# A change to a kernel

A Trainium2 kernel in raw Bass. Each change is traced through the code before it is run; then its result is given, and at the end why.

## The inputs

From the reference program:

~~~python
D_MODEL = 1024
BATCH = 1
SEQ = 256
DEPTH = 1
HEAD_DIM = 64
N_HEADS_MOBA = 8
N_HEADS_RWKV = 8
W_MOBA = N_HEADS_MOBA * HEAD_DIM
W_RWKV = N_HEADS_RWKV * HEAD_DIM
MOBA_BLOCK = 256
MOBA_TOPK = 3
Q_CHUNK = 32
NUM_BUCKETS = 32
MAX_DISTANCE = 1024
D_FF = 2816
DECAY_LORA = 64
AAA_LORA = 64
GATE_LORA = 160
RMS_EPS = 1e-6
GN_EPS = HEAD_DIM * 1e-5
IN_COLS = 3 * W_MOBA + 3 * W_RWKV + 2 * D_MODEL
kernel_name = "hybrid_moba_rwkv7_macaron"
_drawn_inputs = setup_inputs
def setup_inputs(seed: int = 0) -> dict:
    key = jax.random.key(seed)
    ks = iter(jax.random.split(key, 48))
    L, D = DEPTH, D_MODEL
    nrm = lambda shape, s: s * jax.random.normal(next(ks), shape, jnp.float32)
    uni = lambda shape, lo, hi: jax.random.uniform(next(ks), shape, jnp.float32, lo, hi)
    return {
        "x": jax.random.normal(next(ks), (BATCH, SEQ, D), jnp.float32),
        "rel_bias": nrm((NUM_BUCKETS, N_HEADS_MOBA), 0.1),
        "norm_ffn1": 1.0 + nrm((L, D), 0.05),
        "ffn1_gate": _dense(next(ks), (L, D, D_FF), D),
        "ffn1_up": _dense(next(ks), (L, D, D_FF), D),
        "ffn1_down": _dense(next(ks), (L, D_FF, D), D_FF),
        "norm_mix": 1.0 + nrm((L, D), 0.05),
        "w_in": _dense(next(ks), (L, D, IN_COLS), D),
        "mix_rkv": uni((L, 3, W_RWKV), 0.0, 1.0),
        "mix_wag": uni((L, 3, D), 0.0, 1.0),
        "w_lora_a": _dense(next(ks), (L, D, DECAY_LORA), D),
        "w_lora_b": _dense(next(ks), (L, DECAY_LORA, W_RWKV), DECAY_LORA, 0.1),
        "w0": uni((L, W_RWKV), -6.5, -1.5),
        "a_lora_a": _dense(next(ks), (L, D, AAA_LORA), D),
        "a_lora_b": _dense(next(ks), (L, AAA_LORA, W_RWKV), AAA_LORA, 0.1),
        "a0": nrm((L, W_RWKV), 0.1),
        "g_lora_a": _dense(next(ks), (L, D, GATE_LORA), D),
        "g_lora_b": _dense(next(ks), (L, GATE_LORA, W_RWKV), GATE_LORA),
        "k_k": 0.85 + nrm((L, W_RWKV), 0.05),
        "k_a": 1.0 + nrm((L, W_RWKV), 0.05),
        "r_k": nrm((L, N_HEADS_RWKV, HEAD_DIM), 0.1),
        "ln_x_w": 1.0 + nrm((L, W_RWKV), 0.05),
        "ln_x_b": nrm((L, W_RWKV), 0.02),
        "proj_a": _dense(next(ks), (L, W_MOBA, D), W_MOBA),
        "proj_b": _dense(next(ks), (L, W_RWKV, D), W_RWKV),
        "w_out": _dense(next(ks), (L, D, D), D),
        "norm_ffn2": 1.0 + nrm((L, D), 0.05),
        "ffn2_gate": _dense(next(ks), (L, D, D_FF), D),
        "ffn2_up": _dense(next(ks), (L, D, D_FF), D),
        "ffn2_down": _dense(next(ks), (L, D_FF, D), D_FF),
        "norm_final": 1.0 + nrm((D,), 0.05),
    }
def setup_inputs(seed=0):
    import zlib
    import numpy as np
    out = dict(_drawn_inputs(seed))
    spreads = {}
    factors = {'rel_bias': 6.669,
     'w_lora_a': 8.0,
     'w_lora_b': 8.0,
     'a_lora_a': 4.762,
     'a_lora_b': 4.783,
     'a0': 4.563,
     'k_k': 5.559,
     'k_a': 3.994,
     'ln_x_w': 4.118,
     'ln_x_b': 8.0,
     'norm_ffn2': 2.935}
    for name, (base, spread) in spreads.items():
        noise = np.random.default_rng([zlib.crc32(name.encode()), seed]).standard_normal(out[name].shape)
        drawn = base * np.exp(spread * noise) if base else spread * noise
        out[name] = __import__('jax').numpy.asarray(drawn.astype(out[name].dtype))
    for name, factor in factors.items():
        out[name] = (out[name] * factor).astype(out[name].dtype)
    return out
~~~

## The kernel

This version passes the check below. Parts that the changes do not touch are left out, as marked.

~~~python
from contextlib import ExitStack
import concourse.bass as bass
from concourse import mybir
import numpy as np
F32 = mybir.dt.float32
F32R = mybir.dt.float32r
ALU = mybir.AluOpType
ACT = mybir.ActivationFunctionType
P = 128
T = 256
D = 1024
KD = D // P
FF = 2816
FT = FF // P
W = 256
H = 8
HD = 64
WM = H * HD
HT = WM // P
C = 64
NCH = T // C
# ... lines 22 to 34 left out
N_GATE = N_V + WM // W
N_PROJ = N_GATE + 2 * D // W
# ... lines 37 to 41 left out
for _name, _cols in (("norm_ffn1", KD), ("norm_mix", KD), ("norm_ffn2", KD), ("norm_final", KD),
                     ("mix_wag", 3 * KD), ("mix_rkv", 3 * HT), ("w0", HT), ("a0", HT), ("k_k", HT),
# ... lines 44 to 53 stand in the diff
def shape_constants():
# ... lines 55 to 73 stand in the diff
    exact = NB // 2
    large = exact + (np.log(np.maximum(n, exact).astype(np.float32) / np.float32(exact))
                     / np.float32(np.log(MAXD / exact)) * np.float32(NB - exact)).astype(np.int32)
    bucket = np.where(n < exact, n, np.minimum(large, NB - 1))
# ... lines 78 to 89 left out
z_done a_done g_done sig_w a_ready g_ready decay_ready scan_inputs
dve_chain kk_sq_in kk_sq kk_ss kk_norm kk_inv kk_spread kk_scaled rkk_ready rkk_sum rk_wide rk_spread bonus_done
# ... lines 92 to 101 stand in the diff
def trunk(nc, A, consts, out):
    bias_dram = nc.dram_tensor("bias_rows", (H, 384), F32, kind="Internal").ap()
    with ExitStack() as ctx:
        def sb(name, shape, dt=F32, scope=ctx):
# ... lines 106 to 112 stand in the diff
        x = sb("x", [P, KD, T])
        cst = sb("cst", [P, C_ALL])
# ... lines 115 to 117 left out
        rstd = sb("rstd", [P, T + 2])
        bias_sb = sb("bias_sb", [H, 384])
# ... lines 120 to 125 stand in the diff
            return vec[:, VECS[name][0] + i:VECS[name][0] + i + 1]
        with ExitStack() as sc:
# ... lines 128 to 138 left out
        with ExitStack() as mix:
            def mb(name, shape, dt=F32, scope=mix):
                return sb(name, shape, dt, scope)
# ... lines 142 to 149 left out
            aa = mb("aa", [P, HT, T])
            AR = mb("AR", [P, 2, HT, T])
            kt = mb("kt", [P, HT, T])
# ... lines 153 to 158 left out
            dpc = one[:, :, 0:C]
# ... lines 160 to 186 left out
            with ExitStack() as sc:
# ... lines 188 to 191 left out
                stat = mb("stat", [P, H, 8], scope=sc)
            with ExitStack() as sc:
# ... lines 194 to 210 stand in the diff
                pa = mb("pa", [P, 2, 2, T], scope=sc)
                mg = mb("mg", [P, KD, T], scope=sc)
# ... lines 213 to 219 stand in the diff
                  A["ffn2_gate"][0].rearrange("(c p) f -> p c f", p=P)]
# ... lines 221 to 230 left out
        def vector_rows(engine, name, signal):
            (at, cols), src = VECS[name], A[name]
            flat = {1: "d -> d", 2: "l d -> (l d)", 3: "l a d -> (l a d)"}[len(src.shape)]
            src = (src if len(src.shape) == 1 else src.rearrange(flat)).rearrange("(c p) -> c p", p=P)
            engine.dma_start(vec_rows[at:at + cols, :], src).then_inc(signal, 16)
        block = ctx.enter_context(nc.Block())
        @block.sync
        def _(sp):
# ... lines 239 to 247 left out
            for f, base, down in FFN:
# ... lines 249 to 264 left out
                if f == 0:
# ... lines 266 to 276 left out
                    with sp.Fori(0, D // W // 2) as i:
                        for s in range(2):
                            cols = bass.ds(i * (2 * W) + s * W, W)
# ... lines 280 to 296 left out
        def _(pool):
            def squares(q, signal, first, step, pairs=4):
                for c in range(pairs):
                    pool.wait_ge(signal, first + c * step)
                    pair = x[:, 2 * c:2 * c + 2]
# ... lines 302 to 331 left out
            def mixed(which, dst, signal):
# ... lines 333 to 336 left out
                nc.gpsimd.tensor_tensor(dst, dst, h_m[:, :, 1:T + 1], ALU.add).then_inc(signal, 1)
            mixed(0, xa0, sg["xw_ready"])
            pool.wait_ge(sg["tw_done"], 1)
            mixed(2, xa0, sg["xg_ready"])
# ... lines 341 to 346 stand in the diff
        def _(act):
            def hi(n, half, slot, kts=KD):
# ... lines 349 to 351 left out
                nc.scalar.activation(whi[slot][:, 0:kts], raw[slot][:, 0:kts], ACT.Copy).then_inc(sg["hi_ready"], 1)
            def hi_at(n, kts=KD):
                hi(n, landings(n), n % 2, kts)
            def rms_root(q, cols=slice(0, T + 2)):
                act.wait_ge(sg["mean_sq"], q + 1)
                nc.scalar.activation(rstd[:, cols], bank[4][:, cols], ACT.Sqrt,
                                     bias=cst[:, C_EPS:C_EPS + 1]).then_inc(sg["rms_ready"], 1)
# ... lines 359 to 435 left out
            for c in range(6, 20):
# ... lines 437 to 455 left out
                if c in (10, 11):
                    act.wait_ge(sg["bias_flip"], c - 9)
                    for q in range(2 * (c - 10), 2 * (c - 10) + 2):
                        nc.scalar.activation(bias[:, 2 * q:2 * q + 2],
                                             bank[4 + q % 2][:].rearrange("p (h t) -> p h t", h=2),
                                             ACT.Copy).then_inc(sg["bias_ready"], 1)
                if c >= 11:
                    attend(c - 11)
            for q in range(4):
# ... lines 465 to 468 left out
                dst = AX[:, 0, :, 0:HD] if arr is None else arr[:, 0].rearrange("p (h n) -> p h n", n=HD)
                nc.scalar.activation(dst, bank[0][:].rearrange("p (h n) -> p h n", n=HD),
                                     ACT.Copy).then_inc(sg["vt_ready"], 1)
            def norm_square(J):
                ts = slice(J * P, (J + 1) * P)
                act.wait_ge(sg["gdiff"], J + 1)
# ... lines 475 to 517 stand in the diff
            def hi_half(c, half):
                if half == 0:
                    act.wait_ge(w_landed[c % 2], 16 * landings(N_PROJ + c))
                    act.wait_ge(sg["proj_a"], c - 1)
                else:
                    act.wait_ge(sg["multiplied"], N_PROJ + c - 1)
                ks_ = slice(half * HT, (half + 1) * HT)
                nc.scalar.activation(whi[c % 2][:, ks_], raw[c % 2][:, ks_],
                                     ACT.Copy).then_inc(sg["hi_ready"] if half else sg["pa_hi"], 1)
# ... lines 527 to 554 left out
        def _(dve):
            chain = [0]
            def link(ins):
                chain[0] += 1
                ins.then_inc(sg["dve_chain"], 1)
                dve.wait_ge(sg["dve_chain"], chain[0])
            def lo(n, slot, kts=KD):
                dve.wait_ge(sg["hi_ready"], n + 1)
                nc.vector.tensor_tensor(wlo[slot][:, 0:kts], raw[slot][:, 0:kts],
                                        whi[slot][:, 0:kts].bitcast(F32), ALU.subtract).then_inc(sg["lo_ready"], 1)
# ... lines 565 to 798 left out
            for q in range(4):
# ... lines 800 to 803 left out
                dve.wait_ge(sg["vt_done"], 2 * q + 2)
# ... lines 805 to 811 stand in the diff
                nc.vector.tensor_tensor(yy[:, :, ts], yy[:, :, ts],
                                        bank[NORM_BANKS[J][0]][:].rearrange("p (j t) -> p j t", j=HT),
# ... lines 814 to 822 stand in the diff
                link(nc.vector.tensor_tensor(yy[:, :, ts], yy[:, :, ts],
                                             bank[NORM_BANKS[J][0]][:].rearrange("p (j t) -> p j t", j=HT), ALU.mult))
                dve.wait_ge(sg["bonus_done"], 3)
                for j in range(HT):
                    last = nc.vector.scalar_tensor_tensor(out=yy[:, j, ts], in0=yy[:, j, ts], scalar=v("ln_x_w", j),
                                                          in1=k[:, j, ts], op0=ALU.mult, op1=ALU.add)
                link(last)
# ... lines 830 to 901 stand in the diff
                    norm_apply(1)
                dve.wait_ge(sg["yb_hi"], J + 1)
                ts = slice(J * P, (J + 1) * P)
                nc.vector.tensor_tensor(yblo[:, :, ts], kt[:, :, ts], ybhi[:, :, ts].bitcast(F32),
                                        ALU.subtract).then_inc(sg["yb_lo"], 1)
            dve.wait_ge(sg["gate_sigmoid"], 8)
            def gated_a(c):
                dve.wait_ge(sg["proj_a"], c + 1)
                link(nc.vector.tensor_tensor(pa[:, c % 2], gates[:, 2 * c:2 * c + 2], bank2(2 * (c % 2)), ALU.mult))
            def lo_half(c, half):
                if half == 0:
                    dve.wait_ge(sg["pa_hi"], c - 1)
                else:
                    dve.wait_ge(sg["hi_ready"], N_PROJ + c + 1)
# ... lines 916 to 958 left out
        def _(pe):
            mm = nc.tensor.matmul
            def part(dst, lhsT, rhs, start=False):
                return mm(dst, lhsT, rhs, start=start, stop=True, skip_group_check=True)
# ... lines 963 to 1091 left out
            for j in range(HT):
                dst = bank[4 + j // 2][:, (j % 2) * T:(j % 2 + 1) * T]
# ... lines 1094 to 1098 left out
            def attend(i):
                if i < H:
                    j, bs = i // 2, slice(64 * (i % 2), 64 * (i % 2) + 64)
# ... lines 1102 to 1118 left out
                if i >= 2:
                    h = i - 2
                    j, bs = h // 2, slice(64 * (h % 2), 64 * (h % 2) + 64)
# ... lines 1122 to 1130 left out
            for c in range(10, 12):
                pe.wait_ge(sg["lo_ready"], N_RKV + c + 1)
                pe.wait_ge(sg["mix_taken"], c - 1)
                for j in range(2):
                    ts = slice(j * P, (j + 1) * P)
                    dst = bank[c % 2][:, j * T:(j + 1) * T]
# ... lines 1137 to 1157 left out
            for q in range(4):
                if q == 1:
                    attend(9)
                for J in range(2):
                    if q:
                        pe.wait_ge((sg["vt_ready"], sg["tok_ready"])[J], q)
                    else:
                        pe.wait_ge(sg["mix_taken"], 20)
                    for j in range(HT):
                        src = (vv[:, j], AR[:, 0, j], bc[:, j], kc[:, j])[q]
# ... lines 1168 to 1174 stand in the diff
                pe.wait_ge(sg["gsq"], J + 1)
                for j in range(HT):
                    last = part(bank[NORM_BANKS[J][1]][:, 2 * j:2 * j + 2], tmp[:, j, J * P:(J + 1) * P],
                                mat("head_mean")[:, 0:P:HD], j == 0)
                last.then_inc(sg["gvar"], 1)
            def norm_spread(J):
                pe.wait_ge(sg["gscale"], J + 1)
                for j in range(HT):
# ... lines 1183 to 1293 stand in the diff
                    pe.wait_ge(sg["lo_ready"], N_PROJ + c + 1)
                if m == 0 and c >= 2:
                    pe.wait_ge(sg["pa_lo"], c - 1)
                    pe.wait_ge(sg["merged"], c - 1)
                s = c % 2
                for j in range(HT):
                    last = three(bank[2 * s][:, m * T:(m + 1) * T], s, j, slice(m * P, (m + 1) * P),
# ... lines 1301 to 1312 stand in the diff
                s = c % 2
                if c >= 2:
                    proj_a(c, 0)
                    proj_a(c, 1)
                    pe.wait_ge(sg["lo_ready"], N_PROJ + c + 1)
# ... lines 1318 to 1362 left out
~~~

## The check

Each version is built for the chip and then run in the instruction-level simulator with its race detector on. The run must end, and the outputs must be finite and agree with the reference within bounds. A version can fail by a data race, a semaphore race, a deadlock, NaN or inf, wrong values, a read of memory that it has not written, or a refusal by the build. The simulator fills memory that was never written with NaN and refuses most reads of bytes that still belong to an earlier tile.

## Change 1, to the kernel above

~~~diff
--- before.py
+++ after.py
@@ -44,10 +44,11 @@
                      ("k_a", HT), ("r_k", HT), ("ln_x_w", HT), ("ln_x_b", HT)):
     VECS[_name] = (sum(c for _, c in VECS.values()), _cols)
 NVEC = sum(c for _, c in VECS.values())
-CONSTS = ("ident", "flip", "mean_d", "head_sum", "head_mean", "low_a", "low_r", "g2", "lev2", "lev4",
-          "lev8", "lev16", "lev32")
+CONSTS = ("ident", "flip", "mean_d", "head_sum", "head_mean")
 CCOL = {name: i * P for i, name in enumerate(CONSTS)}
-C_SUI, C_EPS = len(CONSTS) * P, len(CONSTS) * P + HD
+CHUNK = ("sui", "low_a", "low_r", "g2", "lev2", "lev4", "lev8", "lev16", "lev32")
+KCOL = {name: len(CONSTS) * P + i * C for i, name in enumerate(CHUNK)}
+C_SUI, C_EPS = KCOL["sui"], len(CONSTS) * P + len(CHUNK) * C
 C_HOT = C_EPS + 2
 C_NEG = C_HOT + 384
 C_ALL = C_NEG + 384
@@ -55,19 +56,19 @@
     c = np.zeros((P, C_ALL), np.float32)
     i = np.arange(P)[:, None]
     j = np.arange(P)[None, :]
-    same = i // C == j // C
     eye = i == j
     mats = {
         "ident": eye, "flip": i + j == P - 1, "mean_d": np.full((P, P), 1.0 / D),
         "head_sum": i // HD == j // HD, "head_mean": (i // HD == j // HD) / HD,
-        "low_a": same & (i < j), "low_r": same & (i <= j),
-        "g2": eye | ((i // 2 == j // 2) & (i < j)),
     }
-    for b in (2, 4, 8, 16, 32):
-        mats[f"lev{b}"] = eye | ((i // (2 * b) == j // (2 * b)) & (i // b % 2 == 1) & (j // b % 2 == 0))
     for name, m in mats.items():
         c[:, CCOL[name]:CCOL[name] + P] = m
-    c[:, C_SUI:C_SUI + HD] = i % HD == np.arange(HD)[None, :]
+    a, b = i % C, np.arange(C)[None, :]
+    inner = {"sui": a == b, "low_a": a < b, "low_r": a <= b, "g2": (a // 2 == b // 2) & (a > b)}
+    for n in (2, 4, 8, 16, 32):
+        inner[f"lev{n}"] = (a == b) | ((a // (2 * n) == b // (2 * n)) & (a // n % 2 == 1) & (b // n % 2 == 0))
+    for name, m in inner.items():
+        c[:, KCOL[name]:KCOL[name] + C] = m
     c[:, C_EPS], c[:, C_EPS + 1] = RMS_EPS, GN_EPS
     dist = T - 1 - np.arange(384)
     n = np.maximum(dist, 0)
@@ -92,10 +93,10 @@
 ab_ready v_ready kc_ready
 s_done logits negmax exp_done prob_ready pt_done pt_ready pv_done ya_hi ya_lo
 vt_done vt_ready tok_done tok_ready
-pair_done pair_ready n_ready g2_ready t2_done
-u_done iu_ready tt_done level_done t2_ready inv_ready invT_ready
-x1_done as_done as_ready rh_done rh_ready phi_done phi_ready st_done st_ready
-y_done y_ready gmean gdiff gsq gvar gstd gscale gspread yb_ready yb_hi yb_lo
+aa_pair tt_pair kt_pair n_masked n_ready tt_masked tt_eye nr_raw kk_raw nr_ready kk_ready
+u_done t_done iu_ready x_done x_ready g_ready2 inv_done inv_ready
+x1_done x1_ready as_done as_ready as_ready_act rh_done rh_ready in_done phi_done phi_ready psi_ready y_in
+st_done st_ready y_done y_ready gmean gdiff gsq gvar gstd gscale gspread yb_ready yb_hi yb_lo
 proj_a pa_hi pa_lo merged m_hi m_lo x_mix
 final_T final_copied final_copied_act out_stored
 """.split()
@@ -106,7 +107,8 @@
             return scope.enter_context(nc.sbuf_tensor(name, shape, dt))
         sg = {n: ctx.enter_context(nc.semaphore(n)) for n in SIGNALS}
         w_landed = [ctx.enter_context(nc.semaphore(f"w_landed{i}")) for i in range(2)]
-        bank = [ctx.enter_context(nc.psum_tensor(f"bank{i}", [P, 512], F32)) for i in range(8)]
+        two = [ctx.enter_context(nc.psum_tensor(f"two{i}", [P, 2, 512], F32)) for i in range(4)]
+        bank = [two[i // 2][:, i % 2] for i in range(8)]
         raw = [sb(f"w_raw{i}", [P, KD, W]) for i in range(2)]
         whi = [sb(f"w_hi{i}", [P, KD, W], F32R) for i in range(2)]
         wlo = [sb(f"w_lo{i}", [P, KD, W], F32R) for i in range(2)]
@@ -120,6 +122,16 @@
         idle = sb("idle", [P, 2])
         def mat(name):
             return cst[:, CCOL[name]:CCOL[name] + P]
+        def inner(name):
+            return cst[:, KCOL[name]:KCOL[name] + C].unsqueeze(1).to_broadcast([P, H, C])
+        def inner4(name):
+            return cst[:, KCOL[name]:KCOL[name] + C].unsqueeze(1).unsqueeze(1).to_broadcast([P, 2, HT, C])
+        def joined(t):
+            return t.rearrange("p s j t -> p (s j) t")
+        def half_banks(i):
+            return two[i][:, :, 0:HT * C].rearrange("p s (j t) -> p s j t", t=C)
+        def paired(i, kind):
+            return two[i][:].rearrange("p s (j a t) -> p a s j t", j=HT, a=2)[:, kind]
         ident, flip = mat("ident"), mat("flip")
         rstd2 = rstd[:, 0:T].unsqueeze(1).to_broadcast([P, 2, T])
         def v(name, i):
@@ -194,17 +206,18 @@
                 vt = mb("vt", [P, 2, WM], scope=sc)
                 bct = mb("bct", [P, 2, WM], scope=sc)
                 kct = mb("kct", [P, 2, WM], scope=sc)
-                NR = mb("NR", [P, H, 2, P], scope=sc)
-                KK = mb("KK", [P, H, 2, P], scope=sc)
-                G = mb("G", [P, H, P], scope=sc)
-                TT = mb("TT", [P, H, P], scope=sc)
-                IU = mb("IU", [P, H, P], scope=sc)
+                NR = mb("NR", [P, 2, 2, 2, HT, C], scope=sc)
+                KK = mb("KK", [P, 2, 2, 2, HT, C], scope=sc)
+                G = mb("G", [P, 2, 2, HT, C], scope=sc)
+                TI = mb("TI", [P, 2, 2, 2, HT, C], scope=sc)
+                TT, IU = TI[:, 0], TI[:, 1]
                 phi = mb("phi", [P, 2, 2, HT, C], scope=sc)
-                state = mb("state", [P, NCH, HT, C], scope=sc)
+                psi = mb("psi", [P, 2, 2, HT, C], scope=sc)
+                state = mb("state", [P, 2, HT, C], scope=sc)
                 AX = mb("AX", [P, 2, H, P], scope=sc)
-                gs = mb("gs", [P, 2 * H], scope=sc)
+                AS = TI[:].rearrange("p a J s j t -> p (a J s j t)").rearrange("p (J h n) -> p J h n", J=2, n=P)
+                gs = mb("gs", [P, 2, 2 * H], scope=sc)
                 gx = mb("gx", [P, HT, P], scope=sc)
-                AS = IU
             with ExitStack() as sc:
                 ybhi = mb("ybhi", [P, HT, T], F32R, scope=sc)
                 yblo = mb("yblo", [P, HT, T], F32R, scope=sc)
@@ -213,7 +226,7 @@
                 mhi = mb("mhi", [P, KD, T], F32R, scope=sc)
                 mlo = mb("mlo", [P, KD, T], F32R, scope=sc)
         h_m1 = h_m[:, :, 1:T + 1]
-        NORM_BANKS = ((0, 1), (4, 5))
+        NORM_BANKS = ((4, 5), (6, 7))
         FINAL = ((0, 1), (5, 6))
         yy = r
         gate_w = [A["ffn1_gate"][0].rearrange("(c p) f -> p c f", p=P),
@@ -341,6 +354,19 @@
             pool.wait_ge(sg["xa_ready"], KD)
             pool.wait_ge(sg["xg_ready"], KD + 1)
             pool.dma_start(bias_w[:], bass.AP(bias_dram.tensor, 0, [[1, P], [384, H], [1, T]])).then_inc(sg["bias_in"], 16)
+            for J in range(2):
+                pool.wait_ge(sg["n_masked"], J + 1)
+                nc.gpsimd.tensor_tensor(joined(NR[:, 0, J]), joined(NR[:, 0, J]), inner("sui"), ALU.add)\
+                    .then_inc(sg["n_ready"], 1)
+            for J in range(2):
+                pool.wait_ge(sg["nr_raw"], J + 1)
+                nc.gpsimd.tensor_tensor(joined(NR[:, 1, J]), joined(NR[:, 1, J]), inner("low_r"), ALU.mult)\
+                    .then_inc(sg["nr_ready"], 1)
+            for a, name in enumerate(("low_a", "low_r")):
+                for J in range(2):
+                    pool.wait_ge(sg["kk_raw"], 2 * J + 2)
+                    nc.gpsimd.tensor_tensor(joined(KK[:, a, J]), joined(KK[:, a, J]), inner(name), ALU.mult)\
+                        .then_inc(sg["kk_ready"], 1)
             squares(2, sg["x_mix"], 1, 1)
             squares(3, sg["x_ffn_odd"], 2 + KD // 2, 1, 3)
         @block.scalar
@@ -475,43 +501,50 @@
                 nc.scalar.activation(tmp[:, :, ts], yy[:, :, ts], ACT.Square).then_inc(sg["gsq"], 1)
             def norm_root(J):
                 act.wait_ge(sg["gvar"], J + 1)
-                nc.scalar.activation(gs[:, 0:H], bank[NORM_BANKS[J][1]][:, 0:H], ACT.Sqrt,
+                nc.scalar.activation(gs[:, J, 0:H], bank[NORM_BANKS[J][1]][:, 0:H], ACT.Sqrt,
                                      bias=cst[:, C_EPS + 1:C_EPS + 2]).then_inc(sg["gstd"], 1)
             for J in range(2):
-                for g in range(2):
-                    hs = slice(4 * g, 4 * g + 4)
-                    act.wait_ge(sg["t2_done"], 2 * J + g + 1)
-                    nc.scalar.activation(TT[:, hs], bank[6 + g][:].rearrange("p (h n) -> p h n", n=P),
-                                         ACT.Copy).then_inc(sg["t2_ready"], 1)
-                if J:
-                    norm_square(0)
-                for lev in range(5):
-                    if J and lev == 2:
-                        norm_root(0)
-                    for g in range(2):
-                        hs = slice(4 * g, 4 * g + 4)
-                        act.wait_ge(sg["level_done"], J * 10 + lev * 2 + g + 1)
-                        nc.scalar.activation(G[:, hs], bank[6 + g][:].rearrange("p (h n) -> p h n", n=P),
-                                             ACT.Copy).then_inc(sg["invT_ready"], 1)
-                for g in range(2):
-                    act.wait_ge(sg["as_done"], 2 * J + g + 1)
-                    nc.scalar.activation(AS[:, 4 * g:4 * g + 4], bank[2 + g][:].rearrange("p (h n) -> p h n", n=P),
-                                         ACT.Copy).then_inc(sg["as_ready"], 1)
-                if J == 0:
+                act.wait_ge(sg["n_masked"], J + 1)
+                nc.scalar.activation(NR[:, 1, J], paired(J, 1), ACT.Copy).then_inc(sg["nr_raw"], 1)
+            for J in range(2):
+                act.wait_ge(sg["kt_pair"], J + 1)
+                for s_ in range(2):
+                    nc.scalar.activation(KK[:, :, J, s_], two[2 + J][:, s_].rearrange("p (j a t) -> p a j t", j=HT, a=2),
+                                         ACT.Copy).then_inc(sg["kk_raw"], 1)
+            for lev in range(5):
+                for J in range(2):
+                    act.wait_ge(sg["t_done"], 2 * lev + J + 1)
+                    nc.scalar.activation(G[:, J], half_banks(2 + J), ACT.Copy).then_inc(sg["g_ready2"], 1)
+                if lev == 0:
                     hi_at(N_PROJ + 1)
                     act.wait_ge(sg["mix_taken"], 20)
-                    for i in range(8):
+                else:
+                    for i in range(2 * (lev - 1), 2 * lev):
                         gate = gates[:, 2 * i:2 * i + 2]
                         nc.scalar.activation(gate, gate, ACT.Sigmoid).then_inc(sg["gate_sigmoid"], 1)
-                act.wait_ge(sg["y_done"], J + 1)
-                for b in range(2):
-                    nc.scalar.activation(yy[64 * b:64 * b + 64, :, J * P:(J + 1) * P],
-                                         bank[b][64 * b:64 * b + 64, :].rearrange("p (j t) -> p j t", t=P),
-                                         ACT.Copy).then_inc(sg["y_ready"], 1)
-            for J in range(2):
-                if J:
-                    norm_square(1)
-                    norm_root(1)
+            for c in range(2):
+                cs = slice(64 * c, 64 * c + 64)
+                act.wait_ge(sg["x1_done"], 1)
+                for J in range(2):
+                    nc.scalar.activation(AX[cs, J, :, HD:P], two[2 + J][cs, c].rearrange("p (h n) -> p h n", n=HD),
+                                         ACT.Copy).then_inc(sg["x1_ready"], 1)
+            for J in range(2):
+                act.wait_ge(sg["as_done"], J + 1)
+                nc.scalar.activation(AS[0:64, J].rearrange("p (s h) n -> p s (h n)", s=2), two[2 * J][0:64],
+                                     ACT.Copy).then_inc(sg["as_ready_act"], 1)
+            act.wait_ge(sg["phi_done"], 1)
+            for c in range(2):
+                nc.scalar.activation(psi[:, c], bank[5 + 2 * c].rearrange("p (J j n) -> p J j n", J=2, n=C),
+                                     ACT.Copy).then_inc(sg["psi_ready"], 1)
+            for c in range(2):
+                nc.scalar.activation(yy[:].rearrange("p j (J c t) -> p c J j t", J=2, c=2)[:, c],
+                                     bank[2 + c].rearrange("p (J j t) -> p J j t", J=2, t=C),
+                                     ACT.Copy).then_inc(sg["y_in"], 1)
+            norm_square(0)
+            norm_square(1)
+            norm_root(0)
+            norm_root(1)
+            for J in range(2):
                 act.wait_ge(sg["yb_ready"], J + 1)
                 nc.scalar.activation(ybhi[:, :, J * P:(J + 1) * P], kt[:, :, J * P:(J + 1) * P],
                                      ACT.Copy).then_inc(sg["yb_hi"], 1)
@@ -805,7 +838,6 @@
                 arr = (vt, None, bct, kct)[q]
                 dst = AX[:, 1, :, 0:HD] if arr is None else arr[:, 1].rearrange("p (h n) -> p h n", n=HD)
                 nc.vector.tensor_copy(dst, bank[1][:].rearrange("p (h n) -> p h n", n=HD)).then_inc(sg["tok_ready"], 1)
-            eye4 = ident.unsqueeze(1).to_broadcast([P, 4, P])
             def norm_centre(J):
                 ts = slice(J * P, (J + 1) * P)
                 dve.wait_ge(sg["gmean"], J + 1)
@@ -814,9 +846,9 @@
                                         ALU.subtract).then_inc(sg["gdiff"], 1)
             def norm_scale(J):
                 dve.wait_ge(sg["gstd"], J + 1)
-                link(nc.vector.reciprocal(gs[:, H:2 * H], gs[:, 0:H]))
+                link(nc.vector.reciprocal(gs[:, J, H:2 * H], gs[:, J, 0:H]))
                 nc.vector.tensor_copy(gx[:].rearrange("p j (a n) -> p (j a) n", a=2),
-                                      gs[:, H:2 * H].unsqueeze(2).to_broadcast([P, H, HD])).then_inc(sg["gscale"], 1)
+                                      gs[:, J, H:2 * H].unsqueeze(2).to_broadcast([P, H, HD])).then_inc(sg["gscale"], 1)
             def norm_apply(J):
                 ts = slice(J * P, (J + 1) * P)
                 dve.wait_ge(sg["gspread"], J + 1)
@@ -830,72 +862,64 @@
                 dve.wait_ge(sg["g_ready"], 2)
                 nc.vector.tensor_tensor(kt[:, :, ts], yy[:, :, ts], gg[:, :, ts], ALU.mult).then_inc(sg["yb_ready"], 1)
             for J in range(2):
-                def mask(name, n):
-                    return mat(name).unsqueeze(1).to_broadcast([P, n, P])
-                for q in range(8):
-                    dve.wait_ge(sg["pair_done"], 8 * J + q + 1)
-                    par, pos, dst = q % 2, q // 2 % 2, (NR, KK)[q // 4]
-                    heads = dst[:, 4 * pos + par:4 * pos + par + 3:2]
-                    src = bank[2 + q % 4][:].rearrange("p (h a t) -> p h a t", h=2, a=2)
-                    nc.vector.tensor_tensor(heads[:, :, 0], src[:, :, 0], mask("low_a", 2), ALU.mult)
-                    nc.vector.tensor_tensor(heads[:, :, 1], src[:, :, 1], mask("low_r", 2),
-                                            ALU.mult).then_inc(sg["pair_ready"], 1)
-                    if q == 3:
-                        dve.wait_ge(sg["pair_ready"], 8 * J + 4)
-                        for g in range(2):
-                            hs = slice(4 * g, 4 * g + 4)
-                            nc.vector.tensor_tensor(NR[:, hs, 0], NR[:, hs, 0], eye4, ALU.add).then_inc(sg["n_ready"], 1)
-                        for g in range(2):
-                            hs = slice(4 * g, 4 * g + 4)
-                            dve.wait_ge(sg["n_ready"], 2 * J + g + 1)
-                            nc.vector.tensor_tensor(G[:, hs], NR[:, hs, 0], mask("g2", 4), ALU.mult).then_inc(sg["g2_ready"], 1)
-                if J:
-                    norm_centre(0)
-                for lev in range(5):
-                    if J and lev == 3:
-                        norm_scale(0)
-                    for g in range(2):
-                        hs = slice(4 * g, 4 * g + 4)
-                        dve.wait_ge(sg["u_done"], J * 10 + lev * 2 + g + 1)
-                        nc.vector.tensor_tensor(IU[:, hs], bank[4 + g][:].rearrange("p (h n) -> p h n", n=P),
-                                                mask(f"lev{2 << lev}", 4), ALU.mult).then_inc(sg["iu_ready"], 1)
+                dve.wait_ge(sg["aa_pair"], J + 1)
+                nc.vector.tensor_tensor(NR[:, 0, J], paired(J, 0), inner4("low_a"), ALU.mult).then_inc(sg["n_masked"], 1)
+                dve.wait_ge(sg["tt_pair"], J + 1)
+                nc.vector.tensor_tensor(TT[:, J], half_banks(2 + J), inner4("g2"), ALU.mult).then_inc(sg["tt_masked"], 1)
+                dve.wait_ge(sg["tt_masked"], J + 1)
+                nc.vector.tensor_tensor(joined(TT[:, J]), joined(TT[:, J]), inner("sui"), ALU.add).then_inc(sg["tt_eye"], 1)
+            for lev in range(5):
+                for J in range(2):
+                    dve.wait_ge(sg["u_done"], 2 * lev + J + 1)
+                    nc.vector.tensor_tensor(IU[:, J], half_banks(J), inner4(f"lev{2 << lev}"), ALU.mult)\
+                        .then_inc(sg["iu_ready"], 1)
+                for J in range(2):
                     if lev < 4:
-                        for g in range(2):
-                            hs = slice(4 * g, 4 * g + 4)
-                            dve.wait_ge(sg["tt_done"], J * 8 + lev * 2 + g + 1)
-                            nc.vector.tensor_copy(TT[:, hs], bank[2 + g][:].rearrange("p (h n) -> p h n", n=P))\
-                                .then_inc(sg["inv_ready"], 1)
-                dve.wait_ge(sg["x1_done"], J + 1)
-                nc.vector.tensor_copy(AX[:, J, :, HD:P], bank[2][:].rearrange("p (h n) -> p h n", n=HD))\
-                    .then_inc(sg["tok_ready"], 1)
-                if J:
-                    norm_apply(0)
-                dve.wait_ge(sg["rh_done"], J + 1)
-                rs = AR[:, 1, :, J * P:(J + 1) * P]
-                nc.vector.tensor_tensor(rs, bank[5][:].rearrange("p (j t) -> p j t", t=P), rs, ALU.add)\
+                        dve.wait_ge(sg["x_done"], 2 * lev + J + 1)
+                        nc.vector.tensor_copy(TT[:, J], half_banks(J)).then_inc(sg["x_ready"], 1)
+                    else:
+                        dve.wait_ge(sg["inv_done"], J + 1)
+                        nc.vector.tensor_copy(G[:, J], half_banks(J)).then_inc(sg["inv_ready"], 1)
+            lo(N_PROJ + 1, 1)
+            for J in range(2):
+                dve.wait_ge(sg["as_done"], J + 1)
+                nc.vector.tensor_copy(AS[64:128, J].rearrange("p (s h) n -> p s (h n)", s=2), two[2 * J + 1][64:128])\
+                    .then_inc(sg["as_ready"], 1)
+            for c in range(2):
+                dve.wait_ge(sg["rh_done"], 1)
+                rs = AR[:, 1].rearrange("p j (J c t) -> p c J j t", J=2, c=2)[:, c]
+                nc.vector.tensor_tensor(rs, bank[c].rearrange("p (J j t) -> p J j t", J=2, t=C), rs, ALU.add)\
                     .then_inc(sg["rh_ready"], 1)
-                if J == 0:
-                    lo(N_PROJ + 1, 1)
-                dve.wait_ge(sg["phi_done"], J + 1)
-                for c in range(2):
-                    src = bank[6 + c][:].rearrange("p (a j n) -> p a j n", a=2, j=HT)
-                    ends = dpc.rearrange("p (j q) n -> p j q n", q=NCH)[:, :, 2 * J + c]
-                    nc.vector.tensor_tensor(phi[:, c, 0], src[:, 0], ends, ALU.add)
-                    last = nc.vector.tensor_copy(phi[:, c, 1], src[:, 1])
-                    if J == 0 and c == 0:
-                        nc.vector.tensor_copy(state[:, 1], src[:, 1])
-                last.then_inc(sg["phi_ready"], 1)
-                dve.wait_ge(sg["phi_ready"], J + 1)
-                for c in range(2):
-                    q = 2 * J + c
-                    if 1 <= q <= 2:
-                        dve.wait_ge(sg["st_done"], q)
-                        for b in range(2):
-                            bs = slice(64 * b, 64 * b + 64)
-                            nc.vector.tensor_tensor(state[bs, q + 1], phi[bs, c, 1],
-                                                    bank[2 + b][bs, 0:HT * C].rearrange("p (j n) -> p j n", n=C),
-                                                    ALU.add).then_inc(sg["st_ready"], 1)
+            dve.wait_ge(sg["phi_done"], 1)
+            for c in (1, 0):
+                ends = dpc.rearrange("p (j J c) n -> p c J j n", J=2, c=2)[:, c]
+                nc.vector.tensor_tensor(phi[:, c], bank[4 + 2 * c].rearrange("p (J j n) -> p J j n", J=2, n=C), ends,
+                                        ALU.add).then_inc(sg["phi_ready"], 1)
+            def state_step(q):
+                dve.wait_ge(sg["psi_ready"], 2)
+                dve.wait_ge(sg["st_done"], q)
+                for b in range(2):
+                    bs = slice(64 * b, 64 * b + 64)
+                    nc.vector.tensor_tensor(state[bs, q - 1], psi[bs, q % 2, q // 2],
+                                            bank[b][bs, 0:HT * C].rearrange("p (j n) -> p j n", n=C),
+                                            ALU.add).then_inc(sg["st_ready"], 1)
+            def y_state(q, where):
+                dve.wait_ge(sg["y_in"], 2)
+                dve.wait_ge(sg["y_done"], q)
+                for b in range(2):
+                    bs = slice(64 * b, 64 * b + 64)
+                    ys = yy[bs, :, q * C:(q + 1) * C]
+                    nc.vector.tensor_tensor(ys, two[where][bs, b, 0:HT * C].rearrange("p (j t) -> p j t", t=C), ys,
+                                            ALU.add).then_inc(sg["y_ready"], 1)
+            state_step(1)
+            state_step(2)
+            y_state(1, 2)
+            y_state(2, 3)
+            y_state(3, 1)
+            norm_centre(0)
             norm_centre(1)
+            norm_scale(0)
+            norm_apply(0)
             norm_scale(1)
             for J in range(2):
                 if J:
@@ -1168,7 +1192,7 @@
                         last = nc.tensor.transpose(bank[J][:, j * P:(j + 1) * P], src[:, J * P:(J + 1) * P], ident)
                     last.then_inc(sg["vt_done"], 1)
             def norm_mean(J):
-                pe.wait_ge(sg["y_ready"], 2 * J + 2)
+                pe.wait_ge(sg["y_ready"], 4 * J + 2)
                 mm(bank[NORM_BANKS[J][0]][:], mat("head_mean"), yy[:, :, J * P:(J + 1) * P], start=True,
                    stop=True).then_inc(sg["gmean"], 1)
             def norm_var(J):
@@ -1183,111 +1207,129 @@
                     last = nc.tensor.transpose(bank[NORM_BANKS[J][0]][:, j * P:(j + 1) * P], gx[:, j], ident)
                 last.then_inc(sg["gspread"], 1)
             pe.wait_ge(sg["ya_lo"], HT)
-            for J in range(2):
-                sl = slice(J * P, (J + 1) * P)
-                pe.wait_ge(sg["ab_ready"], 2)
-                if J:
-                    pe.wait_ge(sg["st_ready"], 2)
-                for q in range(8):
-                    par, pos = q % 2, q // 2 % 2
-                    bs = slice(64 * par, 64 * par + 64)
-                    if q >= 4:
-                        pe.wait_ge(sg["pair_ready"], 8 * J + q - 3)
-                    for t in range(2):
-                        j = 2 * pos + t
-                        last = part(bank[2 + q % 4][:, t * 2 * P:(t + 1) * 2 * P], (aa, kt)[q // 4][bs, j, sl],
-                                    AR[bs, :, j, sl], t == 0)
-                    last.then_inc(sg["pair_done"], 1)
-                for g in range(2):
-                    pe.wait_ge(sg["g2_ready"], 2 * J + g + 1)
-                    for i in range(4):
-                        last = nc.tensor.transpose(bank[6 + g][:, i * P:(i + 1) * P], G[:, 4 * g + i], ident)
-                    last.then_inc(sg["t2_done"], 1)
-                if J:
-                    norm_mean(0)
-                for lev in range(5):
-                    for g in range(2):
-                        if lev == 0:
-                            pe.wait_ge(sg["t2_ready"], 2 * J + g + 1)
-                            pe.wait_ge(sg["pair_ready"], 8 * J + 7 + g)
-                        else:
-                            pe.wait_ge(sg["inv_ready"], 8 * J + 2 * (lev - 1) + g + 1)
-                            for i in range(4):
-                                last = nc.tensor.transpose(bank[6 + g][:, i * P:(i + 1) * P], TT[:, 4 * g + i], ident)
-                            last.then_inc(sg["level_done"], 1)
-                        for i in range(4):
-                            last = part(bank[4 + g][:, i * P:(i + 1) * P], NR[:, 4 * g + i, 0], TT[:, 4 * g + i],
-                                        i == 0)
-                        last.then_inc(sg["u_done"], 1)
-                    if lev == 4:
-                        for h in range(H):
-                            last = part(bank[2][:, h * HD:(h + 1) * HD], KK[:, h, 0], vt[:, J, h * HD:(h + 1) * HD], h == 0)
-                        last.then_inc(sg["x1_done"], 1)
-                    for g in range(2):
-                        pe.wait_ge(sg["iu_ready"], 10 * J + 2 * lev + g + 1)
-                        if lev:
-                            pe.wait_ge(sg["invT_ready"], 10 * J + 2 * (lev - 1) + g + 1)
-                        for i in range(4):
-                            h = 4 * g + i
-                            if lev < 4:
-                                last = part(bank[2 + g][:, i * P:(i + 1) * P], G[:, h], IU[:, h], i == 0)
-                            else:
-                                last = part(bank[6 + g][:, i * P:(i + 1) * P], IU[:, h], G[:, h], i == 0)
-                        last.then_inc(sg["tt_done"] if lev < 4 else sg["level_done"], 1)
-                    if J and lev == 0:
-                        norm_var(0)
-                    if J and lev == 3:
-                        norm_spread(0)
-                pe.wait_ge(sg["tok_ready"], 5 + J)
-                for g in range(2):
-                    pe.wait_ge(sg["invT_ready"], 10 * J + 8 + g + 1)
-                    for i in range(4):
-                        last = part(bank[2 + g][:, i * P:(i + 1) * P], G[:, 4 * g + i], AX[:, J, 4 * g + i], i == 0)
-                    last.then_inc(sg["as_done"], 1)
+            pe.wait_ge(sg["ab_ready"], 2)
+            pe.wait_ge(sg["vt_ready"], 4)
+            pe.wait_ge(sg["tok_ready"], 4)
+            def halves(i):
+                return slice(64 * i, 64 * i + 64)
+            def slots(J):
+                for j in range(HT):
+                    for par in range(2):
+                        for c in range(2):
+                            cols = slice((2 * J + c) * C, (2 * J + c + 1) * C)
+                            yield j, par, c, cols
+            def pair(J, i, lhs, out_cols):
+                for j, par, c, cols in slots(J):
+                    last = part(two[i][halves(c), par, j * P:(j + 1) * P], lhs[halves(par), j, cols],
+                                AR[halves(par), :, j, cols], j == 0)
+                return last
+            for J in range(2):
+                pair(J, J, aa, P).then_inc(sg["aa_pair"], 1)
+                for j, par, c, cols in slots(J):
+                    last = part(two[2 + J][halves(c), par, j * C:(j + 1) * C], AR[halves(par), 0, j, cols],
+                                aa[halves(par), j, cols], j == 0)
+                last.then_inc(sg["tt_pair"], 1)
+            for J in range(2):
+                pe.wait_ge(sg["tt_masked"], J + 1)
+                pair(J, 2 + J, kt, P).then_inc(sg["kt_pair"], 1)
+            for lev in range(5):
+                for J in range(2):
+                    if lev == 0:
+                        pe.wait_ge(sg["n_ready"], J + 1)
+                        pe.wait_ge(sg["nr_raw"], J + 1)
+                        pe.wait_ge(sg["tt_eye"], J + 1)
+                    else:
+                        pe.wait_ge(sg["x_ready"], 2 * (lev - 1) + J + 1)
+                    for j, par, c, cols in slots(J):
+                        at = c ^ par if lev else par
+                        last = part(two[J][halves(c ^ par), c, j * C:(j + 1) * C], NR[halves(c), 0, J, par, j],
+                                    TT[halves(c), J, at, j], j == 0)
+                    last.then_inc(sg["u_done"], 1)
+                    if lev == 0:
+                        pe.wait_ge(sg["kk_raw"], 2 * J + 2)
+                    else:
+                        pe.wait_ge(sg["g_ready2"], 2 * (lev - 1) + J + 1)
+                    for j, par, c, cols in slots(J):
+                        at = c ^ par if lev else par
+                        last = part(two[2 + J][halves(c ^ par), c, j * C:(j + 1) * C], TT[halves(c), J, at, j],
+                                    cst[halves(c), C_SUI:C_SUI + C], j == 0)
+                    last.then_inc(sg["t_done"], 1)
+                for J in range(2):
+                    pe.wait_ge(sg["iu_ready"], 2 * lev + J + 1)
+                    pe.wait_ge(sg["g_ready2"], 2 * lev + J + 1)
+                    for j, par, c, cols in slots(J):
+                        x_ = c ^ par
+                        new, old = IU[halves(x_), J, c, j], G[halves(x_), J, c, j]
+                        lhs, rhs = (old, new) if lev < 4 else (new, old)
+                        last = part(two[J][halves(c), x_, j * C:(j + 1) * C], lhs, rhs, j == 0)
+                    last.then_inc(sg["x_done"] if lev < 4 else sg["inv_done"], 1)
+            pe.wait_ge(sg["kk_ready"], 2)
+            for J in range(2):
                 for h in range(H):
-                    if h % 4 == 0:
-                        pe.wait_ge(sg["as_ready"], 2 * J + h // 4 + 1)
-                    j, bs = h // 2, slice(64 * (h % 2), 64 * (h % 2) + 64)
-                    last = part(bank[5][bs, j * P:(j + 1) * P], AS[:, h, 0:HD], NR[:, h, 1], j == 0)
-                last.then_inc(sg["rh_done"], 1)
+                    for c in range(2):
+                        last = part(two[2 + J][halves(c), c, h * HD:(h + 1) * HD], KK[halves(c), 0, J, h % 2, h // 2],
+                                    vt[halves(c), J, h * HD:(h + 1) * HD], h == 0)
+            last.then_inc(sg["x1_done"], 1)
+            pe.wait_ge(sg["inv_ready"], 2)
+            pe.wait_ge(sg["x1_ready"], 4)
+            for J in range(2):
                 for h in range(H):
-                    j, bs, hc = h // 2, slice(64 * (h % 2), 64 * (h % 2) + 64), slice(h * HD, (h + 1) * HD)
                     for c in range(2):
-                        cs = slice(64 * c, 64 * c + 64)
-                        part(bank[6 + c][bs, j * C:(j + 1) * C], AS[cs, h, 0:HD], bct[cs, J, hc], j == 0)
+                        last = part(two[2 * J + c][halves(c), h // 4, h % 4 * P:(h % 4 + 1) * P],
+                                    G[halves(c), J, c ^ (h % 2), h // 2], AX[halves(c), J, h], h % 4 == 0)
+                last.then_inc(sg["as_done"], 1)
+            pe.wait_ge(sg["as_ready"], 2)
+            pe.wait_ge(sg["as_ready_act"], 2)
+            pe.wait_ge(sg["nr_ready"], 2)
+            for J in range(2):
                 for h in range(H):
-                    j, bs, hc = h // 2, slice(64 * (h % 2), 64 * (h % 2) + 64), slice(h * HD, (h + 1) * HD)
                     for c in range(2):
-                        cs = slice(64 * c, 64 * c + 64)
-                        psi = bank[6 + c][bs, (HT + j) * C:(HT + j + 1) * C]
-                        part(psi, bct[cs, J, hc], AS[cs, h, HD:P])
-                        last = part(psi, kct[cs, J, hc], vt[cs, J, hc])
-                last.then_inc(sg["phi_done"], 1)
-                if J:
-                    pe.wait_ge(sg["yb_ready"], 1)
+                        j, b = h // 2, J * HT + h // 2
+                        last = part(bank[c][halves(h % 2), b * C:(b + 1) * C], AS[halves(c), J, h, 0:HD],
+                                    NR[halves(c), 1, J, h % 2, j], b == 0)
+            last.then_inc(sg["rh_done"], 1)
+            pe.wait_ge(sg["kk_ready"], 4)
+            for J in range(2):
                 for h in range(H):
-                    j, bs, hc = h // 2, slice(64 * (h % 2), 64 * (h % 2) + 64), slice(h * HD, (h + 1) * HD)
-                    dst = bank[h % 2][bs, j * P:(j + 1) * P]
-                    part(dst, AS[:, h, HD:P], NR[:, h, 1], j == 0)
-                    part(dst, vt[:, J, hc], KK[:, h, 1])
-                pe.wait_ge(sg["phi_ready"], J + 1)
-                pe.wait_ge(sg["rh_ready"], J + 1)
-                for c in range(2):
-                    q = 2 * J + c
-                    if q == 0:
-                        continue
-                    if q >= 2:
-                        pe.wait_ge(sg["st_ready"], 2 * (q - 1))
-                    if q < NCH - 1:
-                        for h in range(H):
-                            j, bs = h // 2, slice(64 * (h % 2), 64 * (h % 2) + 64)
-                            last = part(bank[2 + h % 2][bs, j * C:(j + 1) * C], phi[bs, c, 0, j], state[bs, q, j],
-                                        j == 0)
-                        last.then_inc(sg["st_done"], 1)
-                    for h in range(H):
-                        j, bs = h // 2, slice(64 * (h % 2), 64 * (h % 2) + 64)
-                        last = part(bank[h % 2][bs, j * P + c * C:j * P + (c + 1) * C], state[bs, q, j],
-                                    AR[bs, 1, j, q * C:(q + 1) * C])
+                    for c in range(2):
+                        j, b = h // 2, J * HT + h // 2
+                        dst = bank[2 + c][halves(h % 2), b * C:(b + 1) * C]
+                        part(dst, AS[halves(c), J, h, HD:P], NR[halves(c), 1, J, h % 2, j], b == 0)
+                        part(dst, vt[halves(c), J, h * HD:(h + 1) * HD], KK[halves(c), 1, J, h % 2, j])
+            for J in range(2):
+                for h in range(H):
+                    for c in range(2):
+                        b, hc = J * HT + h // 2, slice(h * HD, (h + 1) * HD)
+                        part(bank[4 + 2 * c][halves(h % 2), b * C:(b + 1) * C], AS[halves(c), J, h, 0:HD],
+                             bct[halves(c), J, hc], b == 0)
+                for h in range(H):
+                    for c in range(2):
+                        b, hc = J * HT + h // 2, slice(h * HD, (h + 1) * HD)
+                        dst = bank[5 + 2 * c][halves(h % 2), b * C:(b + 1) * C]
+                        part(dst, bct[halves(c), J, hc], AS[halves(c), J, h, HD:P], b == 0)
+                        last = part(dst, kct[halves(c), J, hc], vt[halves(c), J, hc])
+            last.then_inc(sg["phi_done"], 1)
+            def start_of(q, b, j):
+                return psi[halves(b), 0, 0, j] if q == 1 else state[halves(b), q - 2, j]
+            pe.wait_ge(sg["rh_ready"], 2)
+            pe.wait_ge(sg["phi_ready"], 2)
+            pe.wait_ge(sg["psi_ready"], 2)
+            for q in range(1, NCH):
+                where = (2, 3, 1)[q - 1]
+                if q > 1:
+                    pe.wait_ge(sg["st_ready"], 2 * (q - 1))
+                if q < NCH - 1:
+                    for j in range(HT):
+                        for b in range(2):
+                            last = part(bank[b][halves(b), j * C:(j + 1) * C], phi[halves(b), q % 2, q // 2, j],
+                                        start_of(q, b, j), j == 0)
+                    last.then_inc(sg["st_done"], 1)
+                if q == NCH - 1:
+                    pe.wait_ge(sg["y_in"], 2)
+                for j in range(HT):
+                    for b in range(2):
+                        last = part(two[where][halves(b), b, j * C:(j + 1) * C], start_of(q, b, j),
+                                    AR[halves(b), 1, j, q * C:(q + 1) * C], j == 0)
                 last.then_inc(sg["y_done"], 1)
             def proj_a(c, m):
                 if m == 0 and c < 2:
@@ -1301,12 +1343,15 @@
                                  yahi[:, j], yalo[:, j], j == 0, j == HT - 1)
                 if m == 1:
                     last.then_inc(sg["proj_a"], 1)
+            norm_mean(0)
             norm_mean(1)
             proj_a(0, 0)
+            norm_var(0)
+            proj_a(0, 1)
             norm_var(1)
-            proj_a(0, 1)
+            norm_spread(0)
+            proj_a(1, 0)
             norm_spread(1)
-            proj_a(1, 0)
             proj_a(1, 1)
             pe.wait_ge(sg["yb_lo"], 2)
             for c in range(4):
~~~

### Trace

1. The diff, hunk by hunk.
- Constants: five 128-wide matrices plus nine 64-wide `CHUNK` ones; C_EPS goes from 1728 to 640+576=1216.
- Signals: the pair and level families are replaced, and `x1_ready`, `as_ready_act`, `in_done`, `psi_ready` and `y_in` are added.
- PSUM: `two[0..3]`, each [P,2,512]; `bank[i]` becomes a view. View helpers are added.
- SBUF: NR, KK, G, TI (TT and IU), psi, state, AS over TI, gs. NORM_BANKS is ((4,5),(6,7)).
- Pool: adds the identity to NR[:,0] and masks NR[:,1] and KK.
- ACT: copies for NR[:,1], KK, G, AX, AS low half, psi and yy, then the norms.
- DVE: masks, IU, TT, final G, AS high half, rs, phi, state and y adds, then the norms.
- PE: 64-row blocks for the whole scan; norm_mean waits on `4 * J + 2`; the tail is reordered.

2. Layout and space. Is every view the right size? NR is 2·2·2·4·64=2048 floats, as before. TI is 2048, viewed as AS [2,8,128]=2048. psi adds 4096 B, state loses 2048 B, cst loses 2048 B and gs gains 64 B. The net growth at the scan's peak is about 64 B; the total cannot be formed from printed lines. AX moves up by 2 KiB. It is written only after q=1's transposes, which PE issues after `attend(9)`; the offsets of the attention buffers are left out.

3. Can PE row tiles collide in one bank? Different row tiles may not write one bank at the same time, as the Trainium skill's PSUM page states.
- `pair`: rows halves(par), bank par.
- U and T: rows halves(c), bank c.
- X: rows halves(x_), bank x_.
- x1: rows c, bank c.
- as: `two[2 * J + c]`, rows c.
- rh bank[c], y bank[2+c], phi 4+2c, psi 5+2c, all rows c.
- state and y: rows b, bank b.

Within each phase the bank fixes the row tile. Between phases, as J=0 writes bank 1 with rows 0 after X wrote it with rows 1, but `inv_ready` 2 stands between. rh writes bank 1 with rows 1 after `as_ready` and `as_ready_act` 2.

4. Start flags. In `slots`, j is outermost, so at j=0 the four (par,c) reach four distinct bank × half regions, each cleared once before the others fill. as uses h%4==0 with bank h//4, one start per bank and half. For rh, b==0 occurs at J=0, h=0,1. For y, the AS product starts at b==0 and the vt product accumulates on it; at b=1..7 the bits are clear, so the first product overwrites and the second adds. psi now owns its bank and starts at b==0. J=1 has b from 4 to 7 and does not clear. The groups hold.

5. Is the inverse indexed consistently? At level 0, TT[halves(c),J,par,j] matches `tt_pair`'s destination. U and T land at [halves(c^par), c, j], and IU and G are read at [halves(x_),J,c,j]. X lands at [halves(c), x_, j], and `at = c ^ par` reads it next. The final G is read as `c ^ (h % 2)`. In values, TT is AR[0]ᵀ·aa, the transpose of NR's product, masked a>b inside pairs with the identity added by `tt_eye`. That equals the transposed old G. Levels use G as TTᵀ, so lhs=G, rhs=IU gives TT·IU; level 4 gives its transpose. Masks 2..32 fit C=64.

6. Level-loop counts. At lev=0, J=0, PE waits n_ready 1, nr_raw 1, tt_eye 1 and kk_raw 2, and writes u_done 1, t_done 1; J=1 gives 2 and 2. DVE raises iu_ready to 1, 2 and ACT g_ready2 to 1, 2; X gives x_done 1, 2; x_ready 1, 2. At lev=2, u_done is 5, 6 and the waits are x_ready 3, 4 and g_ready2 3, 4. At lev=4, u_done is 9, 10, g_ready2 is 9, 10, inv_done is 1, 2. Each engine visits J in the same order, with no cycle. Overwrites: U into two[J] follows x_ready; T into two[2+J] follows g_ready2, or kk_raw at level 0; X into two[J] follows iu_ready. G is rewritten after t_done, which PE reaches after the earlier X.

7. Do ACT and DVE read one bank together? ACT takes `paired(J, 1)` only after `n_masked` J+1, when DVE's read of two[J] is over. In the levels DVE reads two[0..1] and ACT two[2..3]. For as, ACT reads two[2J] and DVE two[2J+1]. DVE reads phi from 4, 6 and ACT psi from 5, 7. ACT's yy copy uses 2, 3 while DVE's states use 0, 1. No shared bank appears.

8. First use of all banks by the pairs. Banks 0 and 1 were read by the token copies; `vt_ready` 4 and `tok_ready` 4 release them. Banks 2 to 7 rest on `ya_lo` HT, whose attention producers are left out.

9. Pool. GpSimd operands NR, KK and cst are all SBUF. Has cst landed for it? DVE's masks read cst before `n_masked`, so that wait carries it. PE reads NR[:,0] after n_ready, KK[:,0] after kk_ready 2 (low_a for both J comes first), NR[:,1] after nr_ready 2, and KK[:,1] after kk_ready 4. Each read meets masked data.

10. AS over TT and IU. The last PE readers of TT and IU are level 4's matmuls, issued and completed in order before as_done. DVE's IU write was awaited by iu_ready before them. as J=1 reads G and AX only, so writing AS J=0 during it is safe. G's final write is followed by `inv_ready`, and AX's upper half by `x1_ready` 4.

11. States. q=1 uses psi[:,0,0], state_step(1) writes state[0], q=2 reads state[0], state_step(2) writes state[1], q=3 reads state[1]. PE waits st_ready 2 then 4; each step adds 2. y goes to two[2], two[3], two[1]: the first two after phi_ready 2 and psi_ready 2, the last after `y_in` 2. DVE runs both steps before y_state(1), and PE needs only st_ready, so nothing circles. ACT's y_in waits on phi_done, issued after the y products into banks 2, 3.

12. Norms. y_ready becomes 2, 4, 6. norm_mean(0) waits 2: chunk 1 is added and chunk 0 came with y_in. norm_mean(1) waits 6. Bank 4 is free after y_state(1), bank 6 after y_state(2). proj_a(0) writes bank 0 after st_ready 4; proj_a(1) writes bank 2 after y_ready 6. gs has a J axis. gx is rewritten by norm_scale(1) after norm_apply(0) waited on gspread 1, which PE signals once it has read gx. ACT squares both, then roots both; PE's var(0), var(1), spread(0) each find their input without a later one.

13. Operand forms. The widest views have three free dimensions (rs, ends, paired); KK is split over s_ to stay at three. DVE tensor_tensor takes three 3-D patterns, and each two-input DVE operation starts both in one quadrant. PSUM writes are fp32.

14. Other movers. gate_sigmoid still reaches 8 (levels 1 to 4, two each). `hi_at(N_PROJ + 1)` at level 0 precedes `lo(N_PROJ + 1, 1)`. The late scope's ybhi overlays vt only after yb_ready, past all PE reads.

15. Weighing. No printed line yields a fault. The riskiest access is AS written over TT and IU by two engines, closed by `as_done` behind `iu_ready`. Left-out lines (attention's last readers of banks 6 and 7, remaining uses of moved masks) and the 64 B growth keep some doubt. The forecast is a pass.

Verdict before the run: it passes the check (chance of passing: 80 in 100).

### Result

The version passed the check. It also gave the right result on a Trainium2 chip.

## Why change 1 passed

A near version deadlocked:

~~~text
DeadlockException: Deadlock detected!
simulate(): machine quiescent with 45 timeline(s) still parked — deadlock:
  core 0 I-1567: parked on SemWait { wait: SyncWait { sync_type: semaphore, id: 233, ant_name: Some("gspread"), wait_mode: sem_ge_imm, wait_value: Some(1), wait_reg: None }, receive_overhead_ns: 7 }
  core 0 I-4500: parked on SemWait { wait: SyncWait { sync_type: semaphore, id: 229, ant_name: Some("gsq"), wait_mode: sem_ge_imm, wait_value: Some(2), wait_reg: None }, receive_overhead_ns: 29 }
~~~

From that version to this one:

~~~diff
--- before.py
+++ after.py
@@ -217,5 +217,5 @@
                 AX = mb("AX", [P, 2, H, P], scope=sc)
                 AS = TI[:].rearrange("p a J s j t -> p (a J s j t)").rearrange("p (J h n) -> p J h n", J=2, n=P)
-                gs = mb("gs", [P, 2 * H], scope=sc)
+                gs = mb("gs", [P, 2, 2 * H], scope=sc)
                 gx = mb("gx", [P, HT, P], scope=sc)
             with ExitStack() as sc:
@@ -502,5 +502,5 @@
             def norm_root(J):
                 act.wait_ge(sg["gvar"], J + 1)
-                nc.scalar.activation(gs[:, 0:H], bank[NORM_BANKS[J][1]][:, 0:H], ACT.Sqrt,
+                nc.scalar.activation(gs[:, J, 0:H], bank[NORM_BANKS[J][1]][:, 0:H], ACT.Sqrt,
                                      bias=cst[:, C_EPS + 1:C_EPS + 2]).then_inc(sg["gstd"], 1)
             for J in range(2):
@@ -542,9 +542,8 @@
                                      ACT.Copy).then_inc(sg["y_in"], 1)
             norm_square(0)
+            norm_square(1)
             norm_root(0)
-            for J in range(2):
-                if J:
-                    norm_square(1)
-                    norm_root(1)
+            norm_root(1)
+            for J in range(2):
                 act.wait_ge(sg["yb_ready"], J + 1)
                 nc.scalar.activation(ybhi[:, :, J * P:(J + 1) * P], kt[:, :, J * P:(J + 1) * P],
@@ -848,7 +847,7 @@
             def norm_scale(J):
                 dve.wait_ge(sg["gstd"], J + 1)
-                link(nc.vector.reciprocal(gs[:, H:2 * H], gs[:, 0:H]))
+                link(nc.vector.reciprocal(gs[:, J, H:2 * H], gs[:, J, 0:H]))
                 nc.vector.tensor_copy(gx[:].rearrange("p j (a n) -> p (j a) n", a=2),
-                                      gs[:, H:2 * H].unsqueeze(2).to_broadcast([P, H, HD])).then_inc(sg["gscale"], 1)
+                                      gs[:, J, H:2 * H].unsqueeze(2).to_broadcast([P, H, HD])).then_inc(sg["gscale"], 1)
             def norm_apply(J):
                 ts = slice(J * P, (J + 1) * P)
~~~

The tightest place is the two-block norm tail. PE issues `norm_var(0)`, `norm_var(1)`, then `norm_spread(0)`, so block 1's squares must exist before block 0's scale can be spread. ACT meets this with `norm_square(1)` ahead of the `yb_ready` loop. It needs only `gdiff` 2, which DVE gives by running `norm_centre(1)` before `norm_scale(0)`.

In the near version, ACT reached `norm_square(1)` only at J=1 of that loop, behind `act.wait_ge(sg["yb_ready"], J + 1)` for J=0. `yb_ready` 1 comes from `norm_apply(0)`, which waits `gspread` 1. PE signals that in `norm_spread(0)`, behind `norm_var(1)`'s wait on `gsq` 2. The message names two of the waits: `gspread` at 1 and `gsq` at 2. ACT's wait on `yb_ready` is the likely third link, read from the code.

The rule comes from the code: waits placed on an engine hold everything behind them, so this order closes a cycle.

Moving `norm_root(1)` early also lets ACT write block 1's roots while DVE may still read block 0's. `gs[:, J, 0:H]` keeps the two apart. A version with the new order and the old `gs` was not run.

The trace in hindsight. The forecast was right. Step 12 decided it: "ACT squares both, then roots both", with PE's var(0), var(1), spread(0) finding their inputs. It closed the `gs` overlap only by "gs has a J axis".

Step 2 is false in "AX moves up by 2 KiB": psi adds 4096 B, while state and `cst` lose 2048 B each, so the printed size changes ahead of AX sum to 0.

Steps 2, 8 and 14 rested partly on left-out attention buffers, attention's bank readers or overlay placement. The pass settles these for the check, and the chip's right result supports it. Step 15 ranked AS over TT and IU as riskiest; the near run shows the norm order was fragile.

To carry over. When two blocks' stages are interleaved anew on one engine, list the wait order on every engine of the chain and check that no block-0 result waits behind a block-1 input that itself needs that result. Where a producer now runs ahead, check that each block has its own scratch slice.
